# Token square sums of layers 0 to 5: the tile folding on Vector and GpSimd removed, all eight tiles reduced on TensorE

A Trainium2 kernel in raw Bass, reviewed for correctness before it was run.

## The reference

~~~python
import jax, jax.numpy as jnp
from jax import lax
import numpy as np
import math
D_MODEL = 1024
BATCH = 1
SEQ = 256
DEPTH = 4
CHUNK = 64
QBLOCK = 128
ROPE_THETA = 10000.0
EPS = 1e-6
N_MIXERS = 3
N_A = (DEPTH + 2) // 3
N_B = (DEPTH + 1) // 3
N_C = DEPTH // 3
A_WIDTH = D_MODEL
CONV_WIDTH = 3
B_HEADS = 16
B_HEAD_DIM = 64
B_WIDTH = B_HEADS * B_HEAD_DIM
IDX_HEADS = 8
IDX_DIM = 64
IDX_ROPE_DIM = 32
TOPK_MAX = 256
B_IN_COLS = 4 * B_WIDTH + IDX_HEADS * IDX_DIM + IDX_DIM + IDX_HEADS
C_HEADS = 16
C_Q_LORA = 384
C_KV_LORA = 256
C_NOPE = 64
C_ROPE = 32
C_V = 64
C_QK = C_NOPE + C_ROPE
C_WIDTH = C_HEADS * C_V
C_IN_COLS = C_Q_LORA + C_KV_LORA + C_ROPE + C_WIDTH
def rmsnorm(x, g):
    xf = x.astype(jnp.float32)
    y = xf * lax.rsqrt(jnp.mean(xf * xf, axis=-1, keepdims=True) + EPS)
    return (y * g.astype(jnp.float32)).astype(x.dtype)
def rope(x, pos):
    d = x.shape[-1]
    half = d // 2
    inv = ROPE_THETA ** (-jnp.arange(half, dtype=jnp.float32) / half)
    ang = pos.astype(jnp.float32)[..., None] * inv
    cos = jnp.cos(ang)[:, :, None, :]
    sin = jnp.sin(ang)[:, :, None, :]
    xf = x.astype(jnp.float32)
    x1, x2 = xf[..., :half], xf[..., half:]
    out = jnp.concatenate([x1 * cos - x2 * sin, x2 * cos + x1 * sin], axis=-1)
    return out.astype(x.dtype)
def chunk_visible(q_pos, k_pos):
    return (k_pos // CHUNK)[None, :] <= (q_pos // CHUNK)[:, None]
def short_conv_mixer(xn, w_in, conv_w, conv_b, w_out):
    bg, cg, hv, z = jnp.split(xn @ w_in, 4, axis=-1)
    u = cg * hv
    y = lax.conv_general_dilated(
        u, conv_w[:, None, :].astype(u.dtype), window_strides=(1,),
        padding=[(CONV_WIDTH - 1, 0)], dimension_numbers=("NWC", "WIO", "NWC"),
        feature_group_count=A_WIDTH) + conv_b
    return (bg * y * jax.nn.silu(z)) @ w_out
def dsa_mixer(xn, positions, w_in, q_norm, k_norm, w_out):
    bsz, seq, _ = xn.shape
    cuts = np.cumsum([B_WIDTH, B_WIDTH, B_WIDTH, B_WIDTH, IDX_HEADS * IDX_DIM, IDX_DIM]).tolist()
    q, k, v, z, qi, ki, wi = jnp.split(xn @ w_in, cuts, axis=-1)
    q = rope(rmsnorm(q.reshape(bsz, seq, B_HEADS, B_HEAD_DIM), q_norm), positions)
    k = rope(rmsnorm(k.reshape(bsz, seq, B_HEADS, B_HEAD_DIM), k_norm), positions)
    v = v.reshape(bsz, seq, B_HEADS, B_HEAD_DIM)
    qi = qi.reshape(bsz, seq, IDX_HEADS, IDX_DIM)
    qi = jnp.concatenate([rope(qi[..., :IDX_ROPE_DIM], positions), qi[..., IDX_ROPE_DIM:]], axis=-1)
    ki = ki[:, :, None, :]
    ki = jnp.concatenate([rope(ki[..., :IDX_ROPE_DIM], positions), ki[..., IDX_ROPE_DIM:]], axis=-1)[:, :, 0, :]
    wi = wi * (IDX_HEADS ** -0.5 * IDX_DIM ** -0.5)
    topk = min(TOPK_MAX, seq // 4)
    nb = seq // QBLOCK
    scale = B_HEAD_DIM ** -0.5
    def blocks(t):
        return t.reshape((bsz * nb, QBLOCK) + t.shape[2:])
    bidx = jnp.repeat(jnp.arange(bsz, dtype=jnp.int32), nb)
    qstart = jnp.tile(jnp.arange(nb, dtype=jnp.int32) * QBLOCK, bsz)
    k_pos = jnp.arange(seq, dtype=jnp.int32)
    def attend(args):
        q_b, qi_b, w_b, b, q0 = args
        k_b, v_b, ki_b = k[b], v[b], ki[b]
        rel = jax.nn.relu(jnp.einsum("qhd,sd->qhs", qi_b, ki_b).astype(jnp.float32))
        score = jnp.einsum("qh,qhs->qs", w_b.astype(jnp.float32), rel)
        q_pos = q0 + jnp.arange(QBLOCK, dtype=jnp.int32)
        score = jnp.where(chunk_visible(q_pos, k_pos), score, -jnp.inf)
        top_val, top_idx = lax.top_k(score, topk)
        valid = jnp.isfinite(top_val)
        k_sel = k_b[top_idx]
        v_sel = v_b[top_idx]
        logits = jnp.einsum("qhd,qkhd->qhk", q_b, k_sel).astype(jnp.float32) * scale
        logits = jnp.where(valid[:, None, :], logits, -jnp.inf)
        p = jax.nn.softmax(logits, axis=-1).astype(v_sel.dtype)
        return jnp.einsum("qhk,qkhd->qhd", p, v_sel)
    o = lax.map(attend, (blocks(q), blocks(qi), blocks(wi), bidx, qstart))
    o = o.reshape(bsz, seq, B_WIDTH)
    return (o * jax.nn.silu(z)) @ w_out
def dense_chunk_attention(q, k, v, scale):
    bsz, seq, heads, dqk = q.shape
    nb = seq // QBLOCK
    qb = q.reshape(bsz, nb, QBLOCK, heads, dqk).transpose(1, 0, 2, 3, 4)
    starts = jnp.arange(nb, dtype=jnp.int32) * QBLOCK
    k_pos = jnp.arange(seq, dtype=jnp.int32)
    def attend(args):
        q_b, q0 = args
        logits = jnp.einsum("bqhd,bshd->bhqs", q_b, k).astype(jnp.float32) * scale
        mask = chunk_visible(q0 + jnp.arange(QBLOCK, dtype=jnp.int32), k_pos)
        logits = jnp.where(mask[None, None], logits, -jnp.inf)
        p = jax.nn.softmax(logits, axis=-1).astype(v.dtype)
        return jnp.einsum("bhqs,bshd->bqhd", p, v)
    o = lax.map(attend, (qb, starts))
    return o.transpose(1, 0, 2, 3, 4).reshape(bsz, seq, heads, v.shape[-1])
def mla_mixer(xn, positions, w_in, q_lat_norm, kv_lat_norm, w_uq, w_ukv, q_norm, k_norm, w_out):
    bsz, seq, _ = xn.shape
    cuts = np.cumsum([C_Q_LORA, C_KV_LORA, C_ROPE]).tolist()
    cq, ckv, kr, z = jnp.split(xn @ w_in, cuts, axis=-1)
    q = (rmsnorm(cq, q_lat_norm) @ w_uq).reshape(bsz, seq, C_HEADS, C_QK)
    kv = (rmsnorm(ckv, kv_lat_norm) @ w_ukv).reshape(bsz, seq, C_HEADS, C_NOPE + C_V)
    k_nope, v = kv[..., :C_NOPE], kv[..., C_NOPE:]
    k = jnp.concatenate([k_nope, jnp.broadcast_to(kr[:, :, None, :], (bsz, seq, C_HEADS, C_ROPE))], axis=-1)
    q = rmsnorm(q, q_norm)
    k = rmsnorm(k, k_norm)
    q = jnp.concatenate([q[..., :C_NOPE], rope(q[..., C_NOPE:], positions)], axis=-1)
    k = jnp.concatenate([k[..., :C_NOPE], rope(k[..., C_NOPE:], positions)], axis=-1)
    o = dense_chunk_attention(q, k, v, C_QK ** -0.5).reshape(bsz, seq, C_WIDTH)
    return (o * jax.nn.silu(z)) @ w_out
def first_inputs(seed: int = 0) -> dict:
    key = jax.random.key(seed)
    ks = iter(jax.random.split(key, 32))
    f32 = jnp.float32
    def dense(shape, fan_in):
        return jax.random.normal(next(ks), shape, f32) * fan_in ** -0.5
    def gain(shape):
        return 1.0 + 0.02 * jax.random.normal(next(ks), shape, f32)
    x = jax.random.normal(next(ks), (BATCH, SEQ, D_MODEL), f32)
    offset = jax.random.randint(next(ks), (BATCH,), 0, 64, dtype=jnp.int32) * CHUNK
    positions = offset[:, None] + jnp.arange(SEQ, dtype=jnp.int32)[None, :]
    return {
        "x": x,
        "positions": positions,
        "a_norm": gain((N_A, D_MODEL)),
        "a_w_in": dense((N_A, D_MODEL, 4 * A_WIDTH), D_MODEL),
        "a_conv_w": dense((N_A, CONV_WIDTH, A_WIDTH), CONV_WIDTH),
        "a_conv_b": 0.02 * jax.random.normal(next(ks), (N_A, A_WIDTH), f32),
        "a_w_out": dense((N_A, A_WIDTH, D_MODEL), A_WIDTH),
        "b_norm": gain((N_B, D_MODEL)),
        "b_w_in": dense((N_B, D_MODEL, B_IN_COLS), D_MODEL),
        "b_q_norm": gain((N_B, B_HEAD_DIM)),
        "b_k_norm": gain((N_B, B_HEAD_DIM)),
        "b_w_out": dense((N_B, B_WIDTH, D_MODEL), B_WIDTH),
        "c_norm": gain((N_C, D_MODEL)),
        "c_w_in": dense((N_C, D_MODEL, C_IN_COLS), D_MODEL),
        "c_q_lat_norm": gain((N_C, C_Q_LORA)),
        "c_kv_lat_norm": gain((N_C, C_KV_LORA)),
        "c_w_uq": dense((N_C, C_Q_LORA, C_HEADS * C_QK), C_Q_LORA),
        "c_w_ukv": dense((N_C, C_KV_LORA, C_HEADS * (C_NOPE + C_V)), C_KV_LORA),
        "c_q_norm": gain((N_C, C_QK)),
        "c_k_norm": gain((N_C, C_QK)),
        "c_w_out": dense((N_C, C_WIDTH, D_MODEL), C_WIDTH),
    }
def first_block(x, positions, a_norm, a_w_in, a_conv_w, a_conv_b, a_w_out,
              b_norm, b_w_in, b_q_norm, b_k_norm, b_w_out,
              c_norm, c_w_in, c_q_lat_norm, c_kv_lat_norm, c_w_uq, c_w_ukv, c_q_norm, c_k_norm, c_w_out):
    for i in range(DEPTH):
        kind, j = i % N_MIXERS, i // N_MIXERS
        if kind == 0:
            y = short_conv_mixer(rmsnorm(x, a_norm[j]), a_w_in[j], a_conv_w[j], a_conv_b[j], a_w_out[j])
        elif kind == 1:
            y = dsa_mixer(rmsnorm(x, b_norm[j]), positions, b_w_in[j], b_q_norm[j], b_k_norm[j], b_w_out[j])
        else:
            y = mla_mixer(rmsnorm(x, c_norm[j]), positions, c_w_in[j], c_q_lat_norm[j], c_kv_lat_norm[j],
                          c_w_uq[j], c_w_ukv[j], c_q_norm[j], c_k_norm[j], c_w_out[j])
        x = x + y
    return x
DEPTH_2 = 2
N_MIXERS_2 = 2
EXPAND = 2
D_INNER = EXPAND * D_MODEL
POOL_WINDOWS = (2, 4, 8, 16)
N_POOL_GROUPS = len(POOL_WINDOWS)
POOL_GROUP_DIM = D_INNER // N_POOL_GROUPS
SB_HEADS = 16
SB_QK_DIM = 64
SB_V_DIM = D_INNER // SB_HEADS
SB_QK_WIDTH = SB_HEADS * SB_QK_DIM
Q_BLOCK = 128
RMS_EPS = 1e-6
N_POOL_LAYERS = (DEPTH_2 + 1) // 2
N_SB_LAYERS = DEPTH_2 // 2
def rms_norm(x, g):
    x32 = x.astype(jnp.float32)
    inv = lax.rsqrt(jnp.mean(x32 * x32, axis=-1, keepdims=True) + RMS_EPS)
    return (x32 * inv * g.astype(jnp.float32)).astype(x.dtype)
def causal_pool_minus_self(u, window):
    S = u.shape[1]
    u32 = u.astype(jnp.float32)
    c = jnp.cumsum(u32, axis=1)
    c_shift = jnp.pad(c, ((0, 0), (window, 0), (0, 0)))[:, :S]
    count = jnp.minimum(jnp.arange(S) + 1, window).astype(jnp.float32)
    mean = (c - c_shift) / count[None, :, None]
    return (mean - u32).astype(u.dtype)
def pooling_mixer(u, w_in, w_group, scale, w_out):
    B, S, _ = u.shape
    proj = u @ w_in
    xb, z = jnp.split(proj, 2, axis=-1)
    xg = xb.reshape(B, S, N_POOL_GROUPS, POOL_GROUP_DIM)
    pooled = jnp.stack(
        [causal_pool_minus_self(xg[:, :, gi], w) for gi, w in enumerate(POOL_WINDOWS)],
        axis=2)
    mixed = jnp.einsum('bsgi,gio->bsgo', pooled, w_group).reshape(B, S, D_INNER)
    y = mixed * scale * jax.nn.silu(z)
    return y @ w_out
def stick_breaking_attention(q, k, v):
    S = q.shape[2]
    scale = 1.0 / math.sqrt(q.shape[-1])
    n_blocks = S // Q_BLOCK
    outs = []
    for bi in range(n_blocks):
        q_lo = bi * Q_BLOCK
        k_len = q_lo + Q_BLOCK
        qb = q[:, :, q_lo:q_lo + Q_BLOCK].astype(jnp.float32)
        kb = k[:, :, :k_len].astype(jnp.float32)
        vb = v[:, :, :k_len].astype(jnp.float32)
        z = jnp.einsum('bhqd,bhkd->bhqk', qb, kb) * scale
        q_pos = q_lo + jnp.arange(Q_BLOCK)
        k_pos = jnp.arange(k_len)
        mask = k_pos[None, :] < q_pos[:, None]
        log_beta = jax.nn.log_sigmoid(z)
        log_om = jnp.where(mask, jax.nn.log_sigmoid(-z), 0.0)
        later = lax.cumsum(log_om, axis=3, reverse=True) - log_om
        a = jnp.where(mask, jnp.exp(log_beta + later), 0.0)
        outs.append(jnp.einsum('bhqk,bhkd->bhqd', a, vb))
    return jnp.concatenate(outs, axis=2).astype(v.dtype)
def stick_breaking_mixer(u, w_in, w_out):
    B, S, _ = u.shape
    proj = u @ w_in
    q, k, v, z = jnp.split(
        proj, [SB_QK_WIDTH, 2 * SB_QK_WIDTH, 2 * SB_QK_WIDTH + D_INNER], axis=-1)
    q = q.reshape(B, S, SB_HEADS, SB_QK_DIM).transpose(0, 2, 1, 3)
    k = k.reshape(B, S, SB_HEADS, SB_QK_DIM).transpose(0, 2, 1, 3)
    v = v.reshape(B, S, SB_HEADS, SB_V_DIM).transpose(0, 2, 1, 3)
    o = stick_breaking_attention(q, k, v)
    o = o.transpose(0, 2, 1, 3).reshape(B, S, D_INNER)
    y = o * jax.nn.silu(z)
    return y @ w_out
def second_inputs(seed: int = 0) -> dict:
    key = jax.random.key(seed)
    ks = jax.random.split(key, 10)
    f32 = jnp.float32
    x = jax.random.normal(ks[0], (BATCH, SEQ, D_MODEL), f32)
    norm_g = 1.0 + 0.02 * jax.random.normal(ks[1], (DEPTH_2, D_MODEL), f32)
    pool_w_in = jax.random.normal(ks[2], (N_POOL_LAYERS, D_MODEL, 2 * D_INNER), f32) * D_MODEL ** -0.5
    pool_w = jax.random.normal(ks[3], (N_POOL_LAYERS, N_POOL_GROUPS, POOL_GROUP_DIM, POOL_GROUP_DIM), f32) * POOL_GROUP_DIM ** -0.5
    pool_scale = 1.0 + 0.02 * jax.random.normal(ks[4], (N_POOL_LAYERS, D_INNER), f32)
    pool_w_out = jax.random.normal(ks[5], (N_POOL_LAYERS, D_INNER, D_MODEL), f32) * D_INNER ** -0.5
    sb_w_in = jax.random.normal(ks[6], (N_SB_LAYERS, D_MODEL, 2 * SB_QK_WIDTH + 2 * D_INNER), f32) * D_MODEL ** -0.5
    sb_w_out = jax.random.normal(ks[7], (N_SB_LAYERS, D_INNER, D_MODEL), f32) * D_INNER ** -0.5
    norm_f = 1.0 + 0.02 * jax.random.normal(ks[8], (D_MODEL,), f32)
    return {"x": x, "norm_g": norm_g, "pool_w_in": pool_w_in, "pool_w": pool_w,
            "pool_scale": pool_scale, "pool_w_out": pool_w_out, "sb_w_in": sb_w_in,
            "sb_w_out": sb_w_out, "norm_f": norm_f}
def second_block(x, norm_g, pool_w_in, pool_w, pool_scale, pool_w_out, sb_w_in, sb_w_out, norm_f):
    h = x
    for i in range(DEPTH_2):
        u = rms_norm(h, norm_g[i])
        j = i // N_MIXERS_2
        if i % N_MIXERS_2 == 0:
            h = h + pooling_mixer(u, pool_w_in[j], pool_w[j], pool_scale[j], pool_w_out[j])
        else:
            h = h + stick_breaking_mixer(u, sb_w_in[j], sb_w_out[j])
    return rms_norm(h, norm_f)
def setup_inputs(seed=0):
    out = dict(first_inputs(seed))
    for name, value in second_inputs(seed + 1).items():
        if name != "x":
            out[name + "_2"] = value
    return out
def reference(
    x, positions, a_norm, a_w_in, a_conv_w, a_conv_b, a_w_out, b_norm, b_w_in, b_q_norm,
    b_k_norm, b_w_out, c_norm, c_w_in, c_q_lat_norm, c_kv_lat_norm, c_w_uq, c_w_ukv, c_q_norm,
    c_k_norm, c_w_out, norm_g_2, pool_w_in_2, pool_w_2, pool_scale_2, pool_w_out_2, sb_w_in_2,
    sb_w_out_2, norm_f_2,
):
    x = first_block(
        x, positions, a_norm, a_w_in, a_conv_w, a_conv_b, a_w_out, b_norm, b_w_in, b_q_norm,
        b_k_norm, b_w_out, c_norm, c_w_in, c_q_lat_norm, c_kv_lat_norm, c_w_uq, c_w_ukv,
        c_q_norm, c_k_norm, c_w_out,
    )
    return second_block(
        x, norm_g_2, pool_w_in_2, pool_w_2, pool_scale_2, pool_w_out_2, sb_w_in_2, sb_w_out_2,
        norm_f_2,
    )
_drawn_inputs = setup_inputs
def setup_inputs(seed=0):
    import zlib
    import numpy as np
    out = dict(_drawn_inputs(seed))
    spreads = {}
    factors = {'b_norm': 2.781,
     'b_q_norm': 8.0,
     'b_k_norm': 8.0,
     'c_norm': 8.0,
     'c_q_lat_norm': 8.0,
     'c_kv_lat_norm': 8.0,
     'c_q_norm': 8.0,
     'c_k_norm': 8.0,
     'norm_g_2': 4.042,
     'pool_scale_2': 7.192,
     'norm_f_2': 2.712}
    for name, (base, spread) in spreads.items():
        noise = np.random.default_rng([zlib.crc32(name.encode()), seed]).standard_normal(out[name].shape)
        drawn = base * np.exp(spread * noise) if base else spread * noise
        out[name] = __import__('jax').numpy.asarray(drawn.astype(out[name].dtype))
    for name, factor in factors.items():
        out[name] = (out[name] * factor).astype(out[name].dtype)
    return out
~~~

## The kernel before

This version passed the check below.

Parts that the change does not touch are left out, as marked.

~~~python
from contextlib import ExitStack
import numpy as np
import concourse.bass as bass
from concourse import mybir
F32 = mybir.dt.float32
F32R = mybir.dt.float32r
I32 = mybir.dt.int32
ACT = mybir.ActivationFunctionType
ALU = mybir.AluOpType
ds = bass.ds
P = 128
D = 1024
T = 256
NK = D // P
NT = T // P
SLOT = 4096
EPS = 1e-6
NEG = -1.0e30
HIDDEN = -1.0e38
TAKEN = -3.0e38
TOPK = 64
HEADS = 16
W384 = 384
MAGIC = 12582912.0
TWO_PI = (6.28125, 0.0019350051879882812, float(np.float32(2 * np.pi - 6.28125 - 0.0019350051879882812)))
PI_SAFE = 3.1415925
A0, B0, C0, A1, P0, S0, END = 0, 10, 22, 36, 46, 62, 78
G_A, G_CW, G_CB, G_B, G_C, G_N2, G_NF = 0, 16, 64, 80, 88, 96, 112
G_QL, G_KVL, G_BQ, G_BK, G_CQ, G_CK, G_PS = 120, 123, 125, 126, 127, 128, 129
G_COLS = 145
C_ID, C_ONE, C_TRI, C_RB, C_RI, C_SEL1, C_SEL2, C_INV = 0, 128, 256, 384, 512, 640, 671, 701
C_COLS = 703
# ... lines 33 to 71 left out
def build(nc, a, out):
    ctx = ExitStack()
    with ctx:
# ... lines 75 to 84 left out
        wlo = [put(f"wlo{i}", [P, SLOT], F32R) for i in range(2)]
        xT = put("xT", [P, NK, T])
        xh_at = base[0]
        xh, xl = put("xh", [P, NK, T], F32R), put("xl", [P, NK, T], F32R)
        yh_at = base[0]
        yh, yl = put("yh", [P, NK, T], F32R), put("yl", [P, NK, T], F32R)
        sqx = at("sqx", [P, 2 * NK, T], F32, xh_at)
        sqy = at("sqy", [P, 2 * NK, T], F32, yh_at)
        arena_at = base[0]
        arena = put("arena", [P, 48, T])
        tile_bytes = 4 * T
        y2h = at("y2h", [P, NK, T], F32R, arena_at)
        y2l = at("y2l", [P, NK, T], F32R, arena_at + 8 * tile_bytes)
        ySh = at("ySh", [P, NK, T], F32R, arena_at + 32 * tile_bytes)
        ySl = [at(f"ySl{i}", [P, 4, T], F32R, arena_at + 8 * i * tile_bytes) for i in range(2)]
        pad = [at(f"pad{i}", [P, 4, T + 16], F32, arena_at + (16 + 5 * i) * tile_bytes) for i in range(3)]
# ... lines 101 to 117 left out
        G = put("G", [P, G_COLS])
# ... lines 119 to 138 left out
        acc = ctx.enter_context(nc.psum_tensor("acc", [P, 4, 512], F32))
        aux = ctx.enter_context(nc.psum_tensor("aux", [P, 4, 512], F32))
        sems = {}
        def sem(name):
            if name not in sems:
                sems[name] = ctx.enter_context(nc.semaphore(name))
# ... lines 145 to 160 left out
        ORDER = (2, 3, 1, 0)
        POOL_UNITS = [("x", 0), ("z", 0), ("x", 1), ("mix", 0), ("z", 1), ("x", 2), ("mix", 1), ("z", 2), ("x", 3),
# ... lines 163 to 176 left out
        FILLERS = (("v", 1), ("z", 1), ("z", 2), ("v", 2), ("z", 3), ("v", 3))
        FILL = [(f, 4 * half, 4) for f in range(6) for half in range(2)]
        FILLED = (2, 4, 6, 8, 10, 12)
# ... lines 180 to 285 left out
        def _(act):
            me = Chain(act, sem("act_chain"))
            A = nc.scalar.activation
# ... lines 289 to 307 left out
            def renorm(m, gain):
                if gain is not None:
                    for n in range(NK):
                        act.wait_ge(sem("x_ready"), 4 * m + n // 2 + 1)
                        A(xh[:, n, :], xT[:, n, :], ACT.Copy, scale=G[:, gain + n:gain + n + 1])\
                            .then_inc(sem("xh_ready"), 1)
                        if m == 0 and n == 3:
                            act.wait_ge(sem("first_half"), 64)
                            split_half(0, 0, half_cut(0)[0])
# ... lines 317 to 319 left out
                for n in range(2):
                    act.wait_ge(sem("x_ready"), 4 * m + 2 * n + 2)
                    A(arena[:, 4 * n:4 * n + 4, :], xT[:, 4 * n:4 * n + 4, :], ACT.Square)\
                        .then_inc(sem("sq_ready"), 1)
            def root(m):
                act.wait_ge(sem("ms_ready"), m + 1)
# ... lines 326 to 520 left out
            for i in range(HEADS + 1):
# ... lines 522 to 539 left out
                if i < 14:
                    split_quarter(S0 + 7 + i // 2, i % 2 * 2 + 1)
                if i - 1 in FILLED and FILLERS[FILLED.index(i - 1)][0] == "z":
                    n = FILLERS[FILLED.index(i - 1)][1]
                    silu(32 + 4 * n, 4, 9 + n)
# ... lines 545 to 549 left out
            act.wait_ge(sem("rt_ready"), 7)
            for t in range(NT):
                act.wait_ge(sem("out_psum"), 2 * t + 1)
                A(yrow[:, t, 0:512], acc[:, 2 * t, :], ACT.Copy, scale=rT[:, 4 + t:5 + t])\
                    .then_inc(sem("row_ready"), 1)
        @block.vector
        def _(dve):
            me = Chain(dve, sem("dve_chain"))
            V = nc.vector
            TT, TS, STT = V.tensor_tensor, V.tensor_scalar, V.scalar_tensor_tensor
            def split_half(b, lo, hi):
                TT(wlo[b][:, lo:hi], raw[b][:, lo:hi], whi[b][:, lo:hi].bitcast(F32), ALU.subtract)\
                    .then_inc(lo_ready, 1)
            def split_quarter(u, q):
                if q % 2 == 0:
                    dve.wait_ge(hi_ready, 2 * u + 1 + q // 2)
                c = half_cut(u)[1] // 4
                c = slice(c * q, c * q + c)
                ins = TT(wlo[u % 2][:, c], raw[u % 2][:, c], whi[u % 2][:, c].bitcast(F32), ALU.subtract)
                if q % 2:
                    ins.then_inc(lo_ready, 1)
            def split(u, part=(0, 1)):
                cut, end = half_cut(u)
                if 0 in part:
                    dve.wait_ge(hi_ready, 2 * u + 1)
                    split_half(u % 2, 0, cut)
                if 1 in part:
                    dve.wait_ge(hi_ready, 2 * u + 2)
                    split_half(u % 2, cut, end)
            def renorm(m, gain):
                if m == 0:
                    dve.wait_ge(sem("x_psum"), 1)
                for c in range(5):
                    if c < 4:
                        if m and c < 3:
                            dve.wait_ge(sem("out_bank"), 3 * (m - 1) + c + 1)
                        elif m:
                            dve.wait_ge(unit_done, (A0, B0, C0, A1, P0, S0, END)[m])
                        dst = xT[:, 2 * c:2 * c + 2, :]
                        src = aux[:, c, :].rearrange("p (n t) -> p n t", n=2)
                        if m == 0:
                            V.tensor_copy(dst, src).then_inc(sem("x_ready"), 1)
                        else:
                            TT(dst, src, dst, ALU.add).then_inc(sem("x_ready"), 1)
                    if c and gain is not None:
                        dve.wait_ge(sem("x_ready"), 4 * m + c)
                        for n in (2 * c - 2, 2 * c - 1):
                            dve.wait_ge(sem("xh_ready"), 8 * m + n + 1)
                            STT(xl[:, n, :], xT[:, n, :], G[:, gain + n:gain + n + 1], xh[:, n, :].bitcast(F32),
                                ALU.mult, ALU.subtract).then_inc(sem("xl_ready"), 1)
                    if c and m == 6:
                        dve.wait_ge(sem("x_ready"), 4 * m + c)
                        for n in (2 * c - 2, 2 * c - 1):
                            TS(arena[:, 40 + n, :], xT[:, n, :], G[:, G_NF + n:G_NF + n + 1], None, ALU.mult)\
                                .then_inc(sem("xg_ready"), 1)
                    if m == 0 and c in (2, 4):
                        split(0, (c // 4,))
            def token_squares(m):
                dve.wait_ge(sem("sq_ready"), 2 * m + 2)
                me.link(TT(arena[:, 0:4, :], arena[:, 0:4, :], arena[:, 4:8, :], ALU.add))
                me.link(TT(arena[:, 0:2, :], arena[:, 0:2, :], arena[:, 2:4, :], ALU.add))
                TT(arena[:, 0, :], arena[:, 0, :], arena[:, 1, :], ALU.add).then_inc(sem("sq_sum"), 1)
            def newton(x, ms, t):
                me.link(TT(t, x, x, ALU.mult))
                me.link(STT(t, t, -0.5, ms, ALU.mult, ALU.mult))
                return STT(x, t, 1.5, x, ALU.add, ALU.mult)
            def factor(m, square=False, spread=True):
                dve.wait_ge(sem("ssq_done"), m + 1)
                TS(rT[:, 0:2], aux[:, 0, 0:2], 1.0 / D, EPS, ALU.mult, ALU.add).then_inc(sem("ms_ready"), 1)
                dve.wait_ge(sem("ms_ready"), m + 1)
                dve.wait_ge(sem("sd_ready"), m + 1)
                me.link(V.reciprocal(rT[:, 4:6], rT[:, 2:4]))
                newton(rT[:, 4:6], rT[:, 0:2], rT[:, 6:8]).then_inc(sem("rt_ready"), 1)
                if not spread:
                    return
                dve.wait_ge(sem("r_psum"), m + 1)
                me.link(V.tensor_copy(r[:, :], aux[:, 1, 0:T]))
                if square:
                    TT(r2[:, :], r[:, :], r[:, :], ALU.mult).then_inc(sem("r2_ready"), 1)
            def two(ap):
                return ap.rearrange("p (n t) -> p n t", n=2)
            rb = r[:, :].rearrange("p (n t) -> p n t", n=1).broadcast_to([P, 2, T])
            def take(u, t, name, scale=None, s=None):
                dve.wait_ge(unit_done, u + 1)
                for c in range(2):
                    src, dst = two(acc[:, 2 * (u % 2 if s is None else s) + c, :]), arena[:, t + 2 * c:t + 2 * c + 2, :]
                    if scale is None:
                        ins = TT(dst, src, rb, ALU.mult)
                    else:
                        ins = STT(dst, src, scale, rb, ALU.mult, ALU.mult)
                ins.then_inc(sem(name), 1)
            dve.wait_ge(sem("ga_psum"), 1)
            me.link(V.tensor_copy(G[:, 0:16], acc[:, 3, 0:16]))
            renorm(0, G_A)
            split(1)
            token_squares(0)
            dve.wait_ge(sem("g_psum"), 1)
            V.tensor_copy(G[:, 16:G_COLS], aux[:, 2, 16:G_COLS]).then_inc(sem("g_ready"), 1)
            dve.wait_ge(sem("g_ready"), 1)
            factor(0, square=True)
            def conv_layer(u0, j2, k):
                cgS, u0t, zr, bgr, sz, c1, g, yA = (arena[:, n, :] for n in (10, 11, 12, 13, 14, 15, 16, 17))
                w0 = G_CW + 24 * j2
                def col(n, j):
                    return G[:, ds(j + n, 1)]
                def step(b, j, u):
                    dve.wait_ge(unit_done, u + 1)
                    TT(zr, acc_tile(b, 3), r[:, :], ALU.mult).then_inc(sem("zr_ready"), 1)
                    dve.wait_ge(sem("cg_ready"), j + (8 * k + 1))
                    TT(u0t, cgS, acc_tile(b, 2), ALU.mult).then_inc(sem("u0_ready"), 1)
                    TT(bgr, acc_tile(b, 0), r[:, :], ALU.mult).then_inc(sem("acc_free"), 1)
                    dve.wait_ge(hi_ready, u * 2 + 5)
                    split_half(b, 0, SLOT // 2)
                    dve.wait_ge(sem("u_ready"), j + (8 * k + 1))
                    me.link(TS(c1, upad[:, 2:T + 2], col(w0 + 16, j), col(G_CB + 8 * j2, j), ALU.mult, ALU.add))
                    me.link(STT(c1, upad[:, 1:T + 1], col(w0 + 8, j), c1, ALU.mult, ALU.add))
                    me.link(STT(c1, upad[:, 0:T], col(w0, j), c1, ALU.mult, ALU.add))
                    dve.wait_ge(hi_ready, u * 2 + 6)
                    split_half(b, SLOT // 2, SLOT)
                    dve.wait_ge(sem("gate_ready"), j + (8 * k + 1))
                    TT(yA, c1, g, ALU.mult).then_inc(sem("y_ready"), 1)
                for b in range(2):
                    step(b, b, u0 + b)
                with dve.Fori(1, 4) as i:
                    me.enter(i, 1, 6)
                    for b in range(2):
                        step(b, i * 2 + b, i * 2 + (u0 + b))
                me.leave(3)
            conv_layer(A0, 0, 0)
            split(A0 + 10)
            renorm(1, G_B)
            split(B0 + 1)
            factor(1)
            take(B0, 32, "idx_raw")
            split(B0 + 2)
            u = B0 + 1
            dve.wait_ge(unit_done, u + 1)
            TT(arena[:, 36, :], acc_tile(1, 0), r[:, :], ALU.mult).then_inc(sem("idx_raw"), 1)
            STT(ytmp[0:8, :], acc_tile(1, 2)[0:8], float(8 ** -0.5 * 64 ** -0.5), r[0:8, :], ALU.mult, ALU.mult)\
                .then_inc(sem("wi_raw"), 1)
            split(B0 + 3)
            dve.wait_ge(sem("wi_psum"), 1)
            V.tensor_copy(wi[:, :, :], aux[:, 1, T:T + 16].rearrange("p (t h) -> p t h", t=NT)).then_inc(sem("wi_ready"), 1)
            side, rot = [0], [0]
            def rope_sin(rows, sin, n):
                dve.wait_ge(sem("side_psum"), side[0] + 1)
                if rot[0] >= 2:
                    dve.wait_ge(sem("rope_done"), rot[0] - 1)
                src = two(aux[:, 2 + side[0] % 2, :])[rows, 0:n, :]
                by = sin[rows].rearrange("p (n t) -> p n t", n=1).broadcast_to([rows.stop - rows.start, n, T])
                TT(sin_part[rot[0] % 2][rows, 0:n, :], src, by, ALU.mult).then_inc(sem("side_used"), 1)
                side[0] += 1
                rot[0] += 1
# ... lines 703 to 708 left out
            def head_factor(n, dst, sums, coef, addend, post, const):
                dve.wait_ge(sem("ssq_heads"), n)
                for t in range(NT):
                    c = slice(HEADS * t, HEADS * t + HEADS)
                    ins = TS(mean[:, c], sums[:, c], coef[:, t:t + 1],
                             addend if isinstance(addend, float) else addend[:, t:t + 1], ALU.mult, ALU.add)
                ins.then_inc(sem("hms_ready"), 1)
                dve.wait_ge(sem("hms_ready"), n)
# ... lines 717 to 732 left out
            ALL = slice(0, P)
# ... lines 734 to 738 left out
            for h in range(8):
                dve.wait_ge(sem("idx_relu"), h + 1)
                for t, (lo, hi) in enumerate(((0, P), (P, W384))):
# ... lines 742 to 745 left out
                    else:
                        ins = STT(score[:, lo:hi], src[:, lo:hi], w, score[:, lo:hi], ALU.mult, ALU.add)
                    if t == 0:
                        ins.then_inc(sem("idx_half"), 1)
# ... lines 750 to 758 left out
            def top64(lo, hi):
                s = score[:, lo:hi]
                me.link(STT(s, mask[:, lo:hi], HIDDEN / NEG, s, ALU.mult, ALU.add))
                for _ in range(TOPK // 8):
                    me.link(V.max(top8[:, :], s))
# ... lines 764 to 794 left out
            def softmax_heads(layer, bias, z0, last_out):
                h0 = HEADS * layer
                for i in range(HEADS + 4):
                    if i < HEADS:
# ... lines 799 to 802 left out
                        for n, (lo, hi) in enumerate(((0, P), (P, W384))):
                            ins = V.tensor_tensor_reduce(L[:, lo:hi], S[:, lo:hi], bias[:, lo:hi], -1.0, 3.0e38,
                                                         ALU.add, ALU.min, st[:, n:n + 1])
                        me.link(ins)
                        by = fq.rearrange("p (t h) -> p h t", t=NT)[:, i, :]
                        TT(st[:, 0:2], st[:, 0:2], by, ALU.mult).then_inc(sem("logits"), 1)
                    if 1 <= i <= HEADS:
# ... lines 810 to 815 left out
                        ins.then_inc(sem("p_ready"), 1)
                    if i >= 5 and i % 2:
                        t = (i - 5) // 2
                        gate(t, z0, t % 2, h0 + 2 * t + 2)
# ... lines 820 to 844 left out
            for n, width in ((0, 384), (2, 256)):
                me.link(STT(cf[:, LMEAN + n:LMEAN + n + 2], aux[:, 1, 66 + n:68 + n], 1.0 / width,
                            cf[:, LSCR:LSCR + 2], ALU.mult, ALU.mult))
            TS(cf[:, LMEAN:LMEAN + 4], cf[:, LMEAN:LMEAN + 4], EPS, None, ALU.add).then_inc(sem("lms_ready"), 1)
            me.link(TS(cf[:, KR96:KR96 + 2], aux[:, 1, 64:66], 1 / 96, EPS, ALU.mult, ALU.add))
            dve.wait_ge(sem("lms_ready"), 1)
            rope_sin(K4, sinI, 1)
# ... lines 852 to 955 left out
            for i in range(HEADS + 3):
                if 1 <= i <= HEADS:
                    h = i - 1
                    dve.wait_ge(sem("ln_ready"), h + 1)
                    l = work[:, 2 + h % 2, :]
                    STT(l, work[:, h % 2, :], 0.0, l, ALU.max, ALU.add).then_inc(sem("sp_ready"), 1)
                if i < HEADS:
                    dve.wait_ge(sem("z_psum"), i + 1)
                    if i >= 2:
                        dve.wait_ge(sem("a_ready"), i - 1)
                    TT(work[:, i % 2, :], aux[:, i % 2, 0:W384], mask[:, :], ALU.add).then_inc(sem("zs_ready"), 1)
                if i in FILLED:
                    kind, n = FILLERS[FILLED.index(i)]
# ... lines 969 to 989 left out
            factor(6, spread=False)
            dve.wait_ge(sem("rt_ready"), 7)
            for t in range(NT):
                dve.wait_ge(sem("out_psum"), 2 * t + 2)
                TS(yrow[:, t, 512:1024], acc[:, 2 * t + 1, :], rT[:, 4 + t:5 + t], None, ALU.mult)\
                    .then_inc(sem("row_ready_v"), 1)
        @block.gpsimd
        def _(pool):
            TT, TS = nc.gpsimd.tensor_tensor, nc.gpsimd.tensor_scalar
            me = Chain(pool, sem("pool_chain"))
            nc.gpsimd.memset(grow[:, :, :], 1.0).then_inc(sem("grow_clear"), 1)
            pool.dma_start(table[:, 3, :].bitcast(I32), a["positions"].broadcast_to([P, T]))\
                .then_inc(sem("pos_in"), 16)
            pool.dma_start(mask[:, :], a["chunk_mask"]).then_inc(sem("mask_in"), 16)
            pool.dma_start(head_sel[:, :], a["head_sel"]).then_inc(sem("sel_in"), 16)
            yl_n = [0]
            def y_low(dst, src, high):
                yl_n[0] += 1
                pool.wait_ge(sem("yh_ready"), yl_n[0])
                TT(dst, src, high.bitcast(F32), ALU.subtract).then_inc(sem("yl_ready"), 1)
            def conv_layer(k):
                cgS, u0t, zr, bgr, sz, c1, g, yA = (arena[:, n, :] for n in (10, 11, 12, 13, 14, 15, 16, 17))
                if k == 1:
                    pool.wait_ge(sem("x_ready"), 13)
                    pool.dma_start(count[:, :], a["counts"].broadcast_to([P, 4 * T])).then_inc(sem("count_in"), 16)
                me.link(nc.gpsimd.memset(upad[:, 0:2], 0.0))
                pool.wait_ge(sem("r2_ready"), k + 1)
                y0 = yl_n[0]
                with pool.Fori(0, 8) as j:
                    pool.wait_ge(sem("u0_ready"), j + (8 * k + 1))
                    TT(upad[:, 2:T + 2], u0t, r2[:, :], ALU.mult).then_inc(sem("u_ready"), 1)
                    pool.wait_ge(sem("acc_free"), j + (8 * k + 1))
                    pool.wait_ge(sem("sz_ready"), j + (8 * k + 1))
                    TT(g, bgr, sz, ALU.mult).then_inc(sem("gate_ready"), 1)
                    pool.wait_ge(sem("yh_ready"), j + (y0 + 1))
                    TT(yl[:, ds(j, 1), :], yA, yh[:, ds(j, 1), :].bitcast(F32), ALU.subtract)\
                        .then_inc(sem("yl_ready"), 1)
                yl_n[0] += 8
            pool.wait_ge(sem("pos_in"), 16)
            pool.wait_ge(sem("cst_in"), 16)
            me.link(nc.gpsimd.tensor_copy(arena[:, 24, :], table[:, 3, :].bitcast(I32)))
            def angles(n):
                ang = arena[:, 25, :]
                me.link(TS(ang, arena[:, 24, :], cst[:, C_INV + n:C_INV + n + 1], None, ALU.mult))
                for s, quarter in ((0, 0.25), (1, 0.0)):
                    k_, w_ = arena[:, 26, :], work[:, 2 * n + s, 0:T]
                    me.link(TS(k_, ang, float(1 / (2 * np.pi)), quarter, ALU.mult, ALU.add))
                    me.link(TS(k_, k_, MAGIC, None, ALU.add))
                    me.link(TS(k_, k_, MAGIC, None, ALU.subtract))
                    src, part_ = ang, arena[:, 27, :]
                    for part in TWO_PI:
                        me.link(TS(part_, k_, -part, None, ALU.mult))
                        me.link(TT(w_, src, part_, ALU.add))
                        src = w_
                    if quarter:
                        me.link(TS(w_, w_, float(np.pi / 2), None, ALU.add))
                    TS(w_, w_, -PI_SAFE, PI_SAFE, ALU.max, ALU.min).then_inc(sem("angle_ready"), 1)
            def token_squares(m):
                pool.wait_ge(sem("sq_ready"), 2 * m + 2)
                me.link(TT(arena[:, 0:4, :], arena[:, 0:4, :], arena[:, 4:8, :], ALU.add))
                me.link(TT(arena[:, 0:2, :], arena[:, 0:2, :], arena[:, 2:4, :], ALU.add))
                TT(arena[:, 0, :], arena[:, 0, :], arena[:, 1, :], ALU.add).then_inc(sem("sq_sum"), 1)
            angles(1)
            conv_layer(0)
            token_squares(1)
            angles(0)
            rope_n = [0]
            def rope(tiles, cos, rows, use):
                n = rope_n[0]
                by = cos[rows].rearrange("p (n t) -> p n t", n=1).broadcast_to(list(tiles.shape))
                pool.wait_ge(sem("side_psum"), use + 1)
                me.link(TT(tiles, tiles, by, ALU.mult))
                pool.wait_ge(sem("side_used"), use + 1)
                TT(tiles, tiles, sin_part[n % 2][rows, 0:tiles.shape[1], :], ALU.add).then_inc(sem("rope_done"), 1)
                rope_n[0] += 1
            ALL, K4, Q4 = slice(0, P), slice(64, 96), slice(0, 96)
            pool.wait_ge(sem("table_ready"), 2)
            for n in range(3):
                rope(arena[:, 32 + 2 * n:min(34 + 2 * n, 37), :], table[:, 2, :], ALL, n)
            pool.wait_ge(sem("table_ready"), 4)
            for n in range(8):
                rope(arena[:, 2 * n:2 * n + 2, :], table[:, 0, :], ALL, 3 + n)
            def y_parts(hi, lo):
                pool.wait_ge(sem("y_ready"), yl_n[0] + 1)
                nc.gpsimd.tensor_copy(hi, ytmp[:, :]).then_inc(sem("yh_ready"), 1)
                y_low(lo, ytmp[:, :], hi)
            def attention_low():
                for t in range(NK):
                    y_parts(yh[:, t, :], yl[:, t, :])
            attention_low()
            token_squares(2)
            rope(arena[K4, 39:40, :], table[:, 2, :], K4, 15)
            pool.wait_ge(sem("rope_done"), 12)
            nc.gpsimd.tensor_copy(arena[K4, 16:32, :], arena[K4, 39:40, :].broadcast_to([32, 16, T]))\
                .then_inc(sem("kr_spread"), 1)
            for n in range(8):
                rope(arena[K4, 2 * n:2 * n + 2, :], table[:, 2, :], K4, 16 + n + (4 if n >= 6 else 0))
            attention_low()
            token_squares(3)
            conv_layer(1)
            token_squares(4)
            for i in range(3):
                ins = nc.gpsimd.memset(pad[i][:, :, 0:16], 0.0)
            ins.then_inc(sem("pad_clear"), 1)
            mid = slice(16, 16 + T)
            pool.wait_ge(sem("pad_clear"), 1)
            for g in range(4):
                pool.wait_ge(sem("xb_taken"), 2 * g + 2)
                src = 0
                for n in range(ORDER[g] + 1):
                    w, lo = 2 ** n, 2 ** (n + 1) - 1
                    dst = 1 + n % 2
                    me.link(TT(pad[dst][:, :, lo:16 + T], pad[src][:, :, lo:16 + T],
                               pad[src][:, :, lo - w:16 + T - w], ALU.add))
                    src = dst
                inv = count[:, T * ORDER[g]:T * ORDER[g] + T].rearrange("p (n t) -> p n t", n=1).broadcast_to([P, 4, T])
                pool.wait_ge(sem("count_in"), 16)
                me.link(TT(pad[src][:, :, mid], pad[src][:, :, mid], inv, ALU.mult))
                TT(pad[2][:, :, mid], pad[src][:, :, mid], pad[0][:, :, mid], ALU.subtract).then_inc(sem("pooled"), 1)
                pool.wait_ge(sem("ph_ready"), g + 1)
                TT(pl[:, :, :], pad[2][:, :, mid], ph[:, :, :].bitcast(F32), ALU.subtract).then_inc(sem("pl_ready"), 1)
                pool.wait_ge(sem("pl_ready"), g + 1)
            yl_n[0] += 4
            token_squares(5)
            pool.dma_start(mask[:, :], a["stick_mask"]).then_inc(sem("stick_in"), 16)
            for h in range(HEADS):
                hi, lo = (yh[:, h], yl[:, h]) if h < 8 else (ySh[:, h - 8], ySl[h // 4 - 2][:, h % 4])
                y_parts(hi, lo)
            pool.wait_ge(sem("stick_in"), 16)
        @block.tensor
        def _(pe):
            def mm(out_, lhsT, rhs, start, stop=False):
                return nc.tensor.matmul(out_, lhsT, rhs, start=start, stop=stop, skip_group_check=True)
            def three(out_, wh, wl, h, l, start):
                mm(out_, wh, h, start)
                mm(out_, wh, l, False)
                return mm(out_, wl, h, False)
            def w_view(u, k, c):
                return (whi[u % 2][:, 0:k * c].rearrange("p (k c) -> p k c", k=k),
                        wlo[u % 2][:, 0:k * c].rearrange("p (k c) -> p k c", k=k))
            def unit(u, tiles, h, l, before=None, k0=0, first=True, part=None):
                K, C = unit_shape(u)
                wh, wl = w_view(u, K, C)
                ka, kn = part or (0, K)
                for k in range(ka, ka + kn):
                    if k == 0:
                        pe.wait_ge(lo_ready, 2 * u + 1)
                    if k == (K + 1) // 2:
                        pe.wait_ge(lo_ready, 2 * u + 2)
                    if before:
                        before(k)
                    for n, (o, c, m) in enumerate(tiles):
                        ins = three(o, wh[:, k, c:c + m], wl[:, k, c:c + m], h[:, k0 + k, :], l[:, k0 + k, :],
                                    first and k == 0 and n % 2 == 0)
                if ka + kn == K:
                    ins.then_inc(unit_done, 1)
            def in_tiles(s):
                return [(acc_tile(s, n), P * n, P) for n in range(4)]
            def x_wait(m):
                def before(k):
                    pe.wait_ge(sem("xl_ready"), 8 * m + k + 1)
                    if k == 6 and m == 0:
                        transpose_parameters()
                        pe.wait_ge(sem("cst_in"), 16)
                return before
            def square_sums(m):
                if m < 6:
                    pe.wait_ge(sem("sq_sum"), m + 1)
                for n in range(1 if m < 6 else NK):
                    if m == 6 and n % 4 == 0:
                        pe.wait_ge(sem("sq_ready"), 2 * m + 1 + n // 4)
                    for t in range(NT):
                        ins = mm(aux[:, 0, t:t + 1], arena[:, n, t * P:t * P + P], ones[:, 0:1],
                                 n == 0 and t == 0)
                ins.then_inc(sem("ssq_done"), 1)
            def spread_late(m):
                def before(k):
                    if k == 4:
                        spread(m)
                return before
            def spread(m):
                pe.wait_ge(sem("rt_ready"), m + 1)
                for t in range(NT):
                    ins = mm(aux[:, 1, t * P:t * P + P], rT[:, 4 + t:5 + t].broadcast_to([P, P]), ident, True)
                ins.then_inc(sem("r_psum"), 1)
            def out_unit(u, k0, h, l, wait, first):
                unit(u, [(aux_tile(n), P * n, P) for n in range(NK)], h, l, wait, k0=k0, first=first)
            def last_out_unit(u, k0, h, l, before):
                wh, wl = w_view(u, 4, 1024)
                pe.wait_ge(lo_ready, 2 * u + 2)
                before()
                for n in range(NK):
                    c = slice(P * n, P * n + P)
                    for k in range(4):
                        ins = three(aux_tile(n), wh[:, k, c], wl[:, k, c], h[:, k0 + k, :], l[:, k0 + k, :], False)
                    if n % 2 and n < NK - 1:
                        ins.then_inc(sem("out_bank"), 1)
                ins.then_inc(unit_done, 1)
            pe.wait_ge(sem("ident_in"), 16)
            pe.wait_ge(sem("x_in"), 32)
            for n in range(NK):
                for t in range(NT):
                    ins = nc.tensor.transpose(aux_tile(n)[:, t * P:t * P + P], xrow[:, t, n * P:n * P + P], ident)
            ins.then_inc(sem("x_psum"), 1)
            pe.wait_ge(sem("a_norm_in"), 16)
            nc.tensor.transpose(acc[:, 3, 0:16], grow[0:16, 0, :], ident[0:16, 0:16]).then_inc(sem("ga_psum"), 1)
            def transpose_parameters():
                pe.wait_ge(sem("grow_in"), 16 * 16)
                pe.wait_ge(sem("x_ready"), 3)
                nc.tensor.transpose(aux[:, 2, 0:P], grow[:, 0, :], ident)
                nc.tensor.transpose(aux[:, 2, P:P + 18], grow[0:18, 1, :], ident[0:18, 0:18]).then_inc(sem("g_psum"), 1)
            def out_pair(u, y0):
                out_unit(u, 0, yh, yl, lambda kt: pe.wait_ge(sem("yl_ready"), y0 + kt + 1), True)
                last_out_unit(u + 1, 4, yh, yl, lambda: pe.wait_ge(sem("yl_ready"), y0 + 8))
            def conv_layer(u0, m, k, y0):
                unit(u0, in_tiles(0), xh, xl, x_wait(m))
                square_sums(m)
                unit(u0 + 1, in_tiles(1), xh, xl, spread_late(m))
                whv, wlv = zip(*(w_view(b, 8, 512) for b in range(2)))
                with pe.Fori(1, 4) as i:
                    for b in range(2):
                        pe.wait_ge(sem("acc_free"), i * 2 + (8 * k + b - 1))
                        for kt in range(8):
                            if kt in (0, 4):
                                pe.wait_ge(lo_ready, i * 4 + (2 * (u0 + b) + 1 + kt // 4))
                            for n in range(4):
                                ins = three(acc_tile(b, n), whv[b][:, kt, P * n:P * n + P],
                                            wlv[b][:, kt, P * n:P * n + P], xh[:, kt, :], xl[:, kt, :],
                                            kt == 0 and n % 2 == 0)
                        ins.then_inc(unit_done, 1)
                out_pair(u0 + 8, y0)
# ... lines 1221 to 1243 left out
            def token_sums(dst, squares, rows, by, first):
                n_by = by.shape[1]
                return [(dst[:, HEADS * t + n_by * i:HEADS * t + n_by * i + n_by],
                         squares[rows, i, t * P:t * P + P], by, first and t == 0 and i == 0)
                        for t in range(NT) for i in range(squares.shape[1])]
            def all_of(products):
# ... lines 1250 to 1252 left out
            def between(products, signal, first, each):
                def before(k):
                    for p in products[max(0, k - first) * each:max(0, k - first + 1) * each]:
                        ins = mm(*p)
                        if p is products[-1] and signal:
                            ins.then_inc(sem(signal), 1)
                return before
# ... lines 1260 to 1333 left out
            def softmax_heads(layer, q, k, v):
                h0 = HEADS * layer
                for i in range(HEADS + 3):
# ... lines 1337 to 1351 left out
                    if i >= 3:
                        h = i - 3
                        t, rows = h // 2, slice(64 * (h % 2), 64 * (h % 2) + 64)
                        pe.wait_ge(sem("pt_ready"), h0 + h + 1)
                        if h >= 4 and h % 2 == 0:
                            pe.wait_ge(sem("y_ready"), 8 + 8 * layer + t - 1)
                        o, PT = acc[rows, t % 2, :], work[:, 2 + h % 2, :]
# ... lines 1359 to 1373 left out
            sums = [(aux[:, 1, col + t:col + t + 1], arena[rows, n, t * P:t * P + P], ones[rows, 0:1],
                     col == 64 and t == 0)
                    for col, tiles, rows in ((64, (13,), K4), (66, (8, 9, 10), ALL), (68, (11, 12), ALL))
                    for t in range(NT) for n in tiles]
# ... lines 1378 to 1392 left out
            def ukv(n):
                u = C0 + 4 + n
                wh, wl = w_view(u, 2, 512)
                for k in range(2):
                    pe.wait_ge(lo_ready, 2 * u + 1 + k)
                    for i in range(4):
                        c = slice(P * i, P * i + 64)
                        three(acc_tile(n % 2, i)[K64], wh[:, k, c], wl[:, k, c], yh[:, 3 + k, :], yl[:, 3 + k, :],
                              k == 0 and i % 2 == 0)
                if n:
                    taken("v_ready", 4 + n)
                for k in range(2):
                    vh, vl = (w[:, k, :].rearrange("p (h c) -> p h c", h=4)[:, :, 64:128] for w in (wh, wl))
                    for t in range(NT):
                        tok = slice(t * P, t * P + P)
                        ins = three(aux[:, 0, T * t:T * t + T], yh[:, 3 + k, tok], yl[:, 3 + k, tok], vh, vl,
                                    k == 0 and t == 0)
                ins.then_inc(unit_done, 1)
            def k_sums(n):
# ... lines 1412 to 1530 left out
_INS = ["x", "positions", "a_norm", "a_w_in", "a_conv_w", "a_conv_b", "a_w_out", "b_norm", "b_w_in", "b_q_norm",
# ... lines 1532 to 1534 left out
_FLAT = ["a_norm", "a_conv_w", "a_conv_b", "b_norm", "c_norm", "c_q_lat_norm", "c_kv_lat_norm", "norm_g_2",
         "pool_scale_2", "norm_f_2"]
def kernel(**inputs):
# ... lines 1538 to 1545 left out
    a = {name: nc.dram_tensor("in_" + name, v.shape, mybir.dt.from_np(v.dtype), kind="ExternalInput").ap()
         for name, v in arrays.items()}
    out = nc.dram_tensor("out", (1, T, D), F32, kind="ExternalOutput").ap()
# ... lines 1549 to 1552 left out
~~~

## The change

Each layer needs the sum of squares of every token over 1024 features. Until now Vector (layer 0) or GpSimd (layers 1 to 5) folded the eight squared tiles `arena[:, 0:8, :]` into one tile, and TensorE then reduced that tile against a column of ones. The new version drops the folding and lets TensorE accumulate all eight tiles in PSUM, starting as soon as ScalarE has squared the first half, as the final norm (m = 6) already does. This removes three dependent elementwise steps and one semaphore from each layer's path to its norm factor.

~~~diff
--- before.py
+++ after.py
@@ -603,13 +603,8 @@
                             TS(arena[:, 40 + n, :], xT[:, n, :], G[:, G_NF + n:G_NF + n + 1], None, ALU.mult)\
                                 .then_inc(sem("xg_ready"), 1)
                     if m == 0 and c in (2, 4):
                         split(0, (c // 4,))
-            def token_squares(m):
-                dve.wait_ge(sem("sq_ready"), 2 * m + 2)
-                me.link(TT(arena[:, 0:4, :], arena[:, 0:4, :], arena[:, 4:8, :], ALU.add))
-                me.link(TT(arena[:, 0:2, :], arena[:, 0:2, :], arena[:, 2:4, :], ALU.add))
-                TT(arena[:, 0, :], arena[:, 0, :], arena[:, 1, :], ALU.add).then_inc(sem("sq_sum"), 1)
             def newton(x, ms, t):
                 me.link(TT(t, x, x, ALU.mult))
                 me.link(STT(t, t, -0.5, ms, ALU.mult, ALU.mult))
                 return STT(x, t, 1.5, x, ALU.add, ALU.mult)
@@ -641,9 +636,8 @@
             dve.wait_ge(sem("ga_psum"), 1)
             me.link(V.tensor_copy(G[:, 0:16], acc[:, 3, 0:16]))
             renorm(0, G_A)
             split(1)
-            token_squares(0)
             dve.wait_ge(sem("g_psum"), 1)
             V.tensor_copy(G[:, 16:G_COLS], aux[:, 2, 16:G_COLS]).then_inc(sem("g_ready"), 1)
             dve.wait_ge(sem("g_ready"), 1)
             factor(0, square=True)
@@ -1043,16 +1037,10 @@
                         src = w_
                     if quarter:
                         me.link(TS(w_, w_, float(np.pi / 2), None, ALU.add))
                     TS(w_, w_, -PI_SAFE, PI_SAFE, ALU.max, ALU.min).then_inc(sem("angle_ready"), 1)
-            def token_squares(m):
-                pool.wait_ge(sem("sq_ready"), 2 * m + 2)
-                me.link(TT(arena[:, 0:4, :], arena[:, 0:4, :], arena[:, 4:8, :], ALU.add))
-                me.link(TT(arena[:, 0:2, :], arena[:, 0:2, :], arena[:, 2:4, :], ALU.add))
-                TT(arena[:, 0, :], arena[:, 0, :], arena[:, 1, :], ALU.add).then_inc(sem("sq_sum"), 1)
             angles(1)
             conv_layer(0)
-            token_squares(1)
             angles(0)
             rope_n = [0]
             def rope(tiles, cos, rows, use):
                 n = rope_n[0]
@@ -1076,19 +1064,16 @@
             def attention_low():
                 for t in range(NK):
                     y_parts(yh[:, t, :], yl[:, t, :])
             attention_low()
-            token_squares(2)
             rope(arena[K4, 39:40, :], table[:, 2, :], K4, 15)
             pool.wait_ge(sem("rope_done"), 12)
             nc.gpsimd.tensor_copy(arena[K4, 16:32, :], arena[K4, 39:40, :].broadcast_to([32, 16, T]))\
                 .then_inc(sem("kr_spread"), 1)
             for n in range(8):
                 rope(arena[K4, 2 * n:2 * n + 2, :], table[:, 2, :], K4, 16 + n + (4 if n >= 6 else 0))
             attention_low()
-            token_squares(3)
             conv_layer(1)
-            token_squares(4)
             for i in range(3):
                 ins = nc.gpsimd.memset(pad[i][:, :, 0:16], 0.0)
             ins.then_inc(sem("pad_clear"), 1)
             mid = slice(16, 16 + T)
@@ -1109,9 +1094,8 @@
                 pool.wait_ge(sem("ph_ready"), g + 1)
                 TT(pl[:, :, :], pad[2][:, :, mid], ph[:, :, :].bitcast(F32), ALU.subtract).then_inc(sem("pl_ready"), 1)
                 pool.wait_ge(sem("pl_ready"), g + 1)
             yl_n[0] += 4
-            token_squares(5)
             pool.dma_start(mask[:, :], a["stick_mask"]).then_inc(sem("stick_in"), 16)
             for h in range(HEADS):
                 hi, lo = (yh[:, h], yl[:, h]) if h < 8 else (ySh[:, h - 8], ySl[h // 4 - 2][:, h % 4])
                 y_parts(hi, lo)
@@ -1152,12 +1136,10 @@
                         transpose_parameters()
                         pe.wait_ge(sem("cst_in"), 16)
                 return before
             def square_sums(m):
-                if m < 6:
-                    pe.wait_ge(sem("sq_sum"), m + 1)
-                for n in range(1 if m < 6 else NK):
-                    if m == 6 and n % 4 == 0:
+                for n in range(NK):
+                    if n % 4 == 0:
                         pe.wait_ge(sem("sq_ready"), 2 * m + 1 + n // 4)
                     for t in range(NT):
                         ins = mm(aux[:, 0, t:t + 1], arena[:, n, t * P:t * P + P], ones[:, 0:1],
                                  n == 0 and t == 0)
~~~

## The check

The check is the build for the chip, then a run in the instruction-level simulator with its race detector on. The run must end, and the outputs must be finite and agree with the reference within bounds. The ways it can end:

A. it passes
B. a data race: two accesses to the same memory (SBUF, PSUM or DRAM) that nothing orders, a PSUM bank conflict among them
C. a semaphore race: a wait that different increments can meet, or an increment or clear that is not ordered with a wait and can change what the wait sees
D. deadlock or hang: instructions wait on each other for ever, whether the build finds the cycle, the simulator stops, or the run times out
E. NaN or inf turns up in an output or on the way
F. wrong values: finite, but they differ from the reference by more than the check allows
G. a read of memory that was never written or still holds another tile's data, or an access out of bounds
H. the build refuses the kernel: no space, an operand or instruction that the hardware rules do not allow, or a check of the builder such as low-precision accumulation
I. the chip stops the program with an error

## The review, before the run

**Square tiles, write to read.** ScalarE writes `arena[:, 4n:4n+4, :]` and raises `sq_ready` twice per m. TensorE waits for `2 * m + 1 + n // 4` at n = 0 and n = 4, which gives 2m+1 and 2m+2. ScalarE is the only visible incrementer and works in order. For m = 6 these are the same waits as before the change.

**Square tiles, reuse.** TensorE now reads tiles 0..7 until `ssq_done`; before, it read only tile 0. In the old version `sq_sum` told TensorE that the folding was over, and TensorE alone is seen to wait on it. Any later writer was likely already ordered behind TensorE work that follows `square_sums`. `factor` waits for `ssq_done` before r exists, and `take` uses r. The conv tiles 10..17 and the angle tiles 24..27 do not overlap tiles 0..7.

**xT.** Vector no longer waits for `sq_ready` at m = 0. It still learns that ScalarE has read xT through `ssq_done` in `factor`, well before `renorm(1)` writes xT.

**PSUM.** Only n = 0, t = 0 starts, which clears the bank's written bits. Column 1 then overwrites, and n = 1..7 accumulate in both columns. Vector's read of aux bank 0 (`x_ready` 4m+1) precedes the square that raises `sq_ready` to 2m+1. No other group interleaves.

**Lost edges from GpSimd to TensorE.** `sq_sum` also told TensorE how far GpSimd had come. For layers 1 to 4 `out_pair` waits for the last `yl_ready`, which follows the same GpSimd work. For layer 5 `pl_ready` plays that part. `gate_ready` and `u_ready` cover bgr, sz and r2 for Vector.

**Lost waits on GpSimd, place by place.**
- `angles(0)` runs earlier. It writes arena 25..27 and work 0..1; `angles(1)` wrote work 2..3 and linked its reads of arena 25..27.
- Rope 15 still waits for `side_psum` 16.
- In `conv_layer(1)`, `x_ready` 13 now really gates the counts DMA and the upad clear; before, `sq_ready` 8 implied `x_ready` 16. Count 13 follows an output bank of layer C, so the attention work is finished. The placement of `count` is not shown, but this wait would have been idle before, which suggests it was meant to suffice alone.
- The stick mask load starts earlier. Vector's reads of the old mask in B and C precede `x_ready` 13.

**Least trusted place: the pad clears after `conv_layer(1)`.** pad[0] starts at arena tile 16 with rows of 272 words. Among the conv tiles 10..17, its cleared columns hit g (tile 16, columns 0..15) and yA (tile 17, columns 16..31). The removed `token_squares(4)` used to wait for `sq_ready` 10 between them.
- Vector's last read of g and ScalarE's last read of yA precede the final `yh_ready`, which GpSimd waits for.
- GpSimd's own write of g is covered by the chain `gate_ready`, `y_ready`, `yh_ready`.
- What remains is GpSimd's last `TT(yl[:, ds(j, 1), :], yA, ...)`, which reads yA, directly followed by a GpSimd memset over part of it. No semaphore stands between them.
- This is a write after a read on one in-order engine. Each core serves the same 16 partitions in both instructions; the Trainium skill's GPSIMD Engine Reference warns only about reading what a different core wrote. The values are safe. A detector that demands a semaphore even here would report it, and the self-wait on `pl_ready` shows the author being careful in a similar spot.

**Deadlock and counts.** TensorE waits for less than before and GpSimd for nothing new. Vector's chain loses two links before the conv loop. The Chain class is not shown; its running count should absorb this. A hidden wait on `sq_sum` would hang, but every visible use is gone.

**Numerics.** The same fp32 squares and ones are used; only the order of addition differs. All tiles read have been written.

A 0.72, B 0.16, C 0.02, D 0.03, E 0.01, F 0.02, G 0.02, H 0.01, I 0.01.

Forecast: A.

## The result

The version failed with a data race.

~~~text
RaceCondition: Single-core race (core 0)
WRITE(pad0_68) without proper synchronization with prior op READ(arena_62) which is Pool instruction #178, but this WRITE is only synchronized with Pool instructions through #177.
Prior Instruction I-3848 :  PL TensorTensor out=[dt.float32r@yl_59_set:R[Pool_tmp_3855][[2048, 128], [1, 256]]] in=[dt.float32@arena_62_set+4352:[[12288, 128], [1, 256]], dt.float32@yh_58_set:R[Pool_tmp_3853][[2048, 128], [1, 256]]] op=AluOpType.subtract  update:S[yl_ready]++1
Current Instruction I-3859 :  PL Memset out=[dt.float32@pad0_68_set:[[1088, 128], [272, 4], [1, 16]]] mode=Const constant=0 
~~~

## The repair

A later version passed the same check. Against the failing version:

~~~diff
--- before.py
+++ after.py
@@ -1067,18 +1067,19 @@
             attention_low()
             rope(arena[K4, 39:40, :], table[:, 2, :], K4, 15)
             pool.wait_ge(sem("rope_done"), 12)
             nc.gpsimd.tensor_copy(arena[K4, 16:32, :], arena[K4, 39:40, :].broadcast_to([32, 16, T]))\
                 .then_inc(sem("kr_spread"), 1)
             for n in range(8):
                 rope(arena[K4, 2 * n:2 * n + 2, :], table[:, 2, :], K4, 16 + n + (4 if n >= 6 else 0))
             attention_low()
             conv_layer(1)
+            pool.wait_ge(sem("yl_ready"), yl_n[0])
             for i in range(3):
                 ins = nc.gpsimd.memset(pad[i][:, :, 0:16], 0.0)
             ins.then_inc(sem("pad_clear"), 1)
             mid = slice(16, 16 + T)
             pool.wait_ge(sem("pad_clear"), 1)
             for g in range(4):
                 pool.wait_ge(sem("xb_taken"), 2 * g + 2)
                 src = 0
                 for n in range(ORDER[g] + 1):
~~~

## Why

**The overlap.** `pad[0]` is not separate memory. It is laid over the arena at `arena_at + (16 + 5 * i) * tile_bytes` with i = 0, so it starts at tile 16, word 16 × 256 = 4096 of each partition.

The reported memset writes `[[1088, 128], [272, 4], [1, 16]]`: 16 words at offsets 0, 272, 544 and 816. The second run covers words 4368 to 4383.

The reported read starts at `arena_62_set+4352` for 256 words. Since 4352 / 256 = 17, this is `yA`, tile 17 in `conv_layer`. The two overlap in columns 16 to 31 of `yA`.

**The missing order.** The reader is the last GpSimd instruction of `conv_layer(1)`, `TT(yl[:, ds(j, 1), :], yA, ...)`. After the change the memsets of `pad[i][:, :, 0:16]` follow with no wait between.

The numbers in the message fit the last trip, j = 7.
- In each trip, `gate_ready` lets Vector write `yA` and raise `y_ready`.
- GpSimd then waits for `yh_ready`. The ScalarE step from `y_ready` to `yh_ready` is in lines left out.
- That wait covers GpSimd up to its write of `g`, which fits #177.
- The subtraction after it, which fits #178, raises only `yl_ready`. GpSimd has not waited on that count when the memset starts.

Earlier trips do not matter, because each later trip waits on later GpSimd work.

**How the earlier version closed it.** `token_squares(4)` stood between the two and waited for `sq_ready` 2 × 4 + 2 = 10.
- ScalarE raises that count only after `x_ready` 4 × 4 + 2 + 2 = 20.
- Vector raises that only after TensorE's `out_bank` and `unit_done`.
- `last_out_unit` waits for `yl_ready` at `y0 + 8` before its first matmul.

So the subtraction's own increment came back to GpSimd by way of three other engines. Removing the square sums removed that path too. The `me.link` calls in the same function may also have ordered the pair; the evidence does not separate the two.

**The repair.** One line is added: `pool.wait_ge(sem("yl_ready"), yl_n[0])`. The visible GpSimd code brings `yl_n[0]` to 8 + 8 + 8 + 8 = 32 at this point: two conv layers and two calls of `attention_low`. The wait holds the memset until the last subtraction has signalled completion.

This is a real ordering edge between the two reported instructions and does not merely silence the check. It is also shorter than the old path, because it does not wait for the output matmuls.

**What is unrelated.** The repaired version keeps every other part of the change and passed:
- the new loop in `square_sums`;
- the removal of Vector's `token_squares(0)`;
- the removal of the calls for m = 1, 2, 3 and 5.

Of the deleted calls, only the one for m = 4 stood between the two reported instructions.

**Not settled.** The register-held addresses in the message do not print the trip. The match of #177 and #178 to instructions of trip 7 is inferred from the code order.

## On a chip

Probably no harm, though nothing shown proves it. The Trainium skill's GPSIMD Engine Reference says that each core serves the same 16 partitions in every instruction and starts the next one after finishing its own share, and it warns only about reading what a different core wrote; here every core would overwrite only `yA` values in its own partitions that it had already used. If a core's memset did overtake its reads, columns 16 to 31 of the last `yl` tile could be wrong in that core's partitions.

## The review in hindsight

The review found the exact pair, the overlap in tile 17 columns 16 to 31 and the lost wait for `sq_ready` 10, and named it the least trusted place. It still chose A, with B at 0.16.

"This is a write after a read on one in-order engine" and "The values are safe." answer whether the values would survive; the step that went wrong was to let that decide the forecast. The check asks whether something orders the two accesses. The review left open whether the race detector lets program order on one engine stand for completion, and put the greater weight on yes without a ground for it.

The kernel's own lines pointed the other way. GpSimd waits for its own `pl_ready` at the end of each pooling trip, after a subtraction that reads `pad[2]`. In the trip with g = 1, `ORDER[1]` is 3 and n = 1 writes `pad[2]` again, so that wait stands inside the same pattern, a GpSimd read followed by a GpSimd overwrite, though the `me.link` on the n = 0 step stands there too. GpSimd likewise waits for its own `pad_clear`, and `me.link` stands between many dependent GpSimd steps.

The review cited the `pl_ready` wait as care "in a similar spot" and did not draw the conclusion that an unguarded pair would be reported.

## What to carry to other kernels

When a step is deleted, list the waits inside it and ask which later reuse of memory each one ordered, including reuse by the same engine and through an aliased tensor. For a run with a race detector on, look for a semaphore path that orders an overwrite after an earlier read on the same GpSimd queue; program order did not count here. If the last instruction of a loop signals a semaphore that its own engine has not awaited, check what the instructions after it overwrite, and where the bytes overlap look for a wait that covers that signal.
